# A change to a kernel

A Trainium2 kernel in raw Bass. Each change is traced through the code before it is run; then its result is given, and at the end why.

## The inputs

From the reference program:

~~~python
D_MODEL = 1024
BATCH = 1
SEQ = 512
DEPTH = 2
N_A_LAYERS = DEPTH // 2
N_B_LAYERS = DEPTH - N_A_LAYERS
LRU_WIDTH = D_MODEL
LRU_BLOCKS = 8
LRU_BLOCK_W = LRU_WIDTH // LRU_BLOCKS
CONV_W = 4
LRU_C = 8.0
N_HEADS = 8
HEAD_DIM = D_MODEL // N_HEADS // 2
V_DIM = 2 * HEAD_DIM
QK_WIDTH = N_HEADS * 2 * HEAD_DIM
V_WIDTH = N_HEADS * V_DIM
D_FF = 4 * D_MODEL
Q_BLOCK = 128
NORM_EPS = 1e-6
SUBLN_EPS = 1e-5
kernel_name = "hawk_yoco_diff_attention_trunk"
_drawn_inputs = setup_inputs
def setup_inputs(seed: int = 0) -> dict:
    key = jax.random.key(seed)
    ks = jax.random.split(key, 24)
    f32 = jnp.float32
    nA, nB = N_A_LAYERS, N_B_LAYERS
    res_scale = (2.0 * DEPTH) ** -0.5
    def nrm(k, shape, fan_in, extra=1.0):
        return jax.random.normal(k, shape, f32) * (fan_in ** -0.5) * extra
    def gain(k, shape):
        return 1.0 + 0.02 * jax.random.normal(k, shape, f32)
    a0 = jax.random.uniform(ks[0], (nA, LRU_WIDTH), f32, 0.9, 0.999)
    s0 = a0 ** (1.0 / LRU_C)
    a_lambda = jnp.log(s0) - jnp.log1p(-s0)
    return {
        "x": jax.random.normal(ks[1], (BATCH, SEQ, D_MODEL), f32),
        "a_norm": gain(ks[2], (nA, D_MODEL)),
        "a_w_in": nrm(ks[3], (nA, D_MODEL, 2 * LRU_WIDTH), D_MODEL),
        "a_b_in": 0.01 * jax.random.normal(ks[4], (nA, 2 * LRU_WIDTH), f32),
        "a_conv_w": nrm(ks[5], (nA, CONV_W, LRU_WIDTH), CONV_W),
        "a_conv_b": 0.01 * jax.random.normal(ks[6], (nA, LRU_WIDTH), f32),
        "a_gate_w": nrm(ks[7], (nA, 2, LRU_BLOCKS, LRU_BLOCK_W, LRU_BLOCK_W), LRU_BLOCK_W),
        "a_gate_b": 0.01 * jax.random.normal(ks[8], (nA, 2, LRU_WIDTH), f32),
        "a_lambda": a_lambda,
        "a_w_out": nrm(ks[9], (nA, LRU_WIDTH, D_MODEL), LRU_WIDTH, res_scale),
        "kv_norm": gain(ks[10], (D_MODEL,)),
        "w_kv": nrm(ks[11], (D_MODEL, QK_WIDTH + V_WIDTH), D_MODEL),
        "b_norm": gain(ks[12], (nB, D_MODEL)),
        "b_w_q": nrm(ks[13], (nB, D_MODEL, QK_WIDTH), D_MODEL),
        "b_lam": 0.1 * jax.random.normal(ks[14], (nB, 4, HEAD_DIM), f32),
        "b_subln": gain(ks[15], (nB, V_DIM)),
        "b_w_o": nrm(ks[16], (nB, V_WIDTH, D_MODEL), V_WIDTH, res_scale),
        "mlp_norm": gain(ks[17], (DEPTH, D_MODEL)),
        "mlp_w1": nrm(ks[18], (DEPTH, D_MODEL, D_FF), D_MODEL),
        "mlp_w2": nrm(ks[19], (DEPTH, D_FF, D_MODEL), D_FF, res_scale),
        "final_norm": gain(ks[20], (D_MODEL,)),
    }
def setup_inputs(seed=0):
    import zlib
    import numpy as np
    out = dict(_drawn_inputs(seed))
    spreads = {}
    factors = {'a_norm': 8.0,
     'a_b_in': 3.252,
     'a_conv_b': 3.303,
     'a_gate_b': 8.0,
     'kv_norm': 26.019,
     'b_norm': 25.632,
     'b_subln': 64.0,
     'mlp_norm': 10.268,
     'final_norm': 8.734,
     'b_lam': 4.408}
    for name, (base, spread) in spreads.items():
        noise = np.random.default_rng([zlib.crc32(name.encode()), seed]).standard_normal(out[name].shape)
        drawn = base * np.exp(spread * noise) if base else spread * noise
        out[name] = __import__('jax').numpy.asarray(drawn.astype(out[name].dtype))
    for name, factor in factors.items():
        out[name] = (out[name] * factor).astype(out[name].dtype)
    return out
~~~

## The kernel

This version passes the check below. Parts that the changes do not touch are left out, as marked.

~~~python
import math
from contextlib import ExitStack
import numpy as np
import concourse.bass as bass
from concourse import mybir
P = 128
D = 1024
S = 512
NCH = D // P
HEADS = 8
HEAD_DIM = D // HEADS // 2
V_DIM = 2 * HEAD_DIM
D_FF = 4 * D
GROUPS = D_FF // D
CONV_W = 4
TILE = NCH * P
QB = S // P
NORM_EPS = 1e-6
SUBLN_EPS = 1e-5
LRU_C = 8.0
LAM_INIT = 0.8 - 0.6 * math.exp(-0.3)
GELU_C = math.sqrt(2.0 / math.pi)
GELU_CUBIC = 0.044715
SLOPE_0 = 2.0 ** (-8.0 / HEADS)
MASKED = 3.0e38
T_XB = 0
T_YB = T_XB + NCH
T_OUT = T_YB + NCH
T_MLP0 = T_OUT + NCH
T_V = T_MLP0 + 2 * NCH * GROUPS
T_KQ = T_V + NCH
T_O = T_KQ + 2 * HEADS
T_MLP1 = T_O + NCH
TILES = T_MLP1 + 2 * NCH * GROUPS
O_A = 0
O_Y = O_A + NCH
O_M0 = O_Y + NCH
O_U0 = O_M0 + NCH
O_KV = O_U0 + NCH * GROUPS
O_Q = O_KV + NCH
O_ATT = O_Q + NCH
O_M1 = O_ATT + NCH
O_U1 = O_M1 + NCH
N_A, N_M0, N_KV, N_M1, N_FINAL = range(5)
COLS = {}
# ... lines 46 to 48 left out
                  ("mlp_norm", 2 * NCH), ("final_norm", NCH), ("subln", 1)):
    COLS[_name] = _at
    _at += _n
NCOLS = _at
BANK_COLS, BANK_STATS = 6, 7
BANK_GATES = ((4, 5), (6, 7))
BANK_SCORES, BANK_T, BANK_O = 2, 6, 7
RING = 4
XC = 4
WARM_UP = 4
RAWS = 2
OPEN = 3
POOL_LO = range(RING, T_OUT)
DECAY_AT = {0: range(0, 4), 1: range(4, 8)}
SQRT_AT = 1
SCAN_AT = {2: (0, 1), 3: (2, 3), 4: (4, 5), 5: (6, 7)}
GATED_AT = {2: (0, 1), 3: (2, 3), 4: (4,), 5: (5,), 6: (6,), 7: (7,)}
SPLIT_AT = {2: T_OUT + 1, 3: T_OUT + 2, 6: T_OUT + 3}
POOL_OUT = (2, 5)
DVE_OUT = (0, 1, 3, 4, 6, 7)
def at(first, i, per):
    return first if i is None else i * per + first
def build(nc, x_t, weights, gate_weights, vectors, lam_vecs, out_t):
    F32 = mybir.dt.float32
    F32R = mybir.dt.float32r
    ACT = mybir.ActivationFunctionType
    ALU = mybir.AluOpType
    keep = ExitStack()
    with keep:
        def sb(name, shape, dt, stack=keep):
            return stack.enter_context(nc.sbuf_tensor(name, shape, dt))
        def sem(name):
            return keep.enter_context(nc.semaphore(name))
# ... lines 82 to 108 left out
        PAD = CONV_W - 1
        xb_pad = [flat_v[:, 3 * S + i * (S + PAD):3 * S + (i + 1) * (S + PAD)] for i in range(2)]
        GW = 2 * NCH * P
# ... lines 112 to 125 left out
        sub = sb("sub", [P, 3, S], F32)
# ... lines 127 to 134 left out
        ps = keep.enter_context(nc.psum_tensor("ps", [P, 8, S], F32))
# ... lines 136 to 142 left out
        tile_done = sem("tile_done")
# ... lines 144 to 188 left out
        sub_guess = sem("sub_guess")
        sub_rstd = sem("sub_rstd")
# ... lines 191 to 198 left out
        def col(name, n=0):
            c = COLS[name] + n
            return vec[:, c:c + 1]
        class Own:
            def __init__(self, eng, s):
                self.eng, self.s, self.n, self.i, self.per = eng, s, 0, None, 0
            def step(self, ins):
                ins.then_inc(self.s, 1)
                self.n += 1
            def wait(self):
                self.eng.wait_ge(self.s, at(self.n, self.i, self.per))
            def enter(self, i, per):
                self.i, self.per, self.first = i, per, self.n
            def leave(self, times):
                assert self.n == self.first + self.per, (self.n, self.first, self.per)
                self.i, self.n = None, self.first + self.per * times
# ... lines 215 to 217 left out
            def load(t, slot):
                sp.dma_start(w_raw[:, slot, :], weights[t]).then_inc(raw_in[slot], 16)
# ... lines 220 to 238 left out
        def _(pool):
# ... lines 240 to 247 left out
            def accumulate(n, chunks=NCH):
                for m in range(chunks):
                    pool.wait_ge(sq_done, n * NCH + m + 1)
                    if n * NCH + m:
                        pool.wait_ge(acc_done, n * NCH + m)
                    if m == 0:
                        nc.gpsimd.tensor_copy(acc[:, :], work[:, 0, :]).then_inc(acc_done, 1)
                    else:
                        nc.gpsimd.tensor_tensor(acc[:, :], acc[:, :], work[:, m % 2, :],
                                                ALU.add).then_inc(acc_done, 1)
            def newton(v, guess, guess_sq, result, done):
                own.step(nc.gpsimd.tensor_tensor(guess_sq, guess_sq, v, ALU.mult))
                own.wait()
                n = guess_sq.shape[1]
                own.step(nc.gpsimd.tensor_tensor(guess_sq, three_halves[:, 0:n], guess_sq,
                                                 ALU.subtract))
                own.wait()
                nc.gpsimd.tensor_tensor(result, guess, guess_sq, ALU.mult).then_inc(done, 1)
            def split_lo(t):
                pool.wait_ge(whi_done, t + 1)
                nc.gpsimd.tensor_tensor(w_lo[:, t % RING, :], w_raw[:, t % RAWS, :],
                                        w_hi[:, t % RING, :], ALU.subtract).then_inc(wlo_done, 1)
            def gated_input(m):
                pool.wait_ge(gates_act, m + 1)
                nc.gpsimd.tensor_tensor(lru_x[:, m, :], lru_x[:, m, :], xc[m % XC],
                                        ALU.mult).then_inc(ix_done, 1)
# ... lines 274 to 282 left out
            for c in range(NCH):
# ... lines 284 to 286 left out
                nc.gpsimd.tensor_scalar(lru_r[:, c, :], lru_r[:, c, :], -1.0, 1.0,
                                        ALU.mult, ALU.add).then_inc(lru_a, 1)
            split_lo(T_OUT - 1)
            for c in range(NCH):
# ... lines 291 to 299 left out
            own.step(nc.gpsimd.iota(bias[:, :], pattern=[[-1, S]], base=S - P, channel_multiplier=1,
                                    allow_small_or_imprecise_dtypes=True))
            own.wait()
            nc.gpsimd.affine_select(out=ident[:, :], in_=ident[:, :], compare_op=ALU.not_equal,
                                    fill=1.0, base=0, pattern=[[-1, P]],
                                    channel_multiplier=1).then_inc(consts_done, 1)
            own.step(nc.gpsimd.affine_select(out=bias[:, :], in_=bias[:, :], compare_op=ALU.is_ge,
                                             fill=MASKED, base=S - P, pattern=[[-1, S]],
                                             channel_multiplier=1))
            own.wait()
            nc.gpsimd.tensor_scalar(bias[:, :], bias[:, :], SLOPE_0, 0.0, ALU.mult,
                                    ALU.add).then_inc(consts_done, 1)
            accumulate(N_KV)
            def head_values(h, i, p):
                if i is not None or h >= 2:
                    pool.wait_ge(att_mm, at(h - 1, i, 2))
                src = value[:, :, h * P:(h + 1) * P] if i is None else \
                    value[:, :, bass.ds(i * (2 * P) + h * P, P)]
                nc.gpsimd.tensor_copy(value_h[:, p, :, :], src).then_inc(value_done, 1)
            def sub_newton(h, i):
                pool.wait_ge(sub_guess, at(h + 1, i, 2))
                newton(sub[:, 0, :], sub[:, 1, :], sub[:, 2, :], sub[:, 2, :], sub_rstd)
            pool.wait_ge(bank_read, T_KQ)
            head_values(0, None, 0)
            head_values(1, None, 1)
            with pool.Fori(0, (HEADS - 2) // 2) as i:
                own.enter(i, 4)
                for k in range(2):
                    head_values(2 + k, i, k)
                    sub_newton(k, i)
                own.leave((HEADS - 2) // 2)
            sub_newton(HEADS - 2, None)
            sub_newton(HEADS - 1, None)
            accumulate(N_M1)
            accumulate(N_FINAL, NCH - 1)
            pool.wait_ge(rstd_done, N_FINAL + 2)
            for m in POOL_OUT:
                pool.wait_ge(gained, m + 1)
                nc.gpsimd.tensor_tensor(att[:, m, :], att[:, m, :], rstd[:, :],
                                        ALU.mult).then_inc(out_pool, 1)
        @block.scalar
        def _(act):
            own = Own(act, act_own)
            def split_hi(t, i=None, per=0):
                if i is None and t >= TILES:
                    return
                act.wait_ge(raw_in[t % RAWS], at(16 * (t // RAWS + 1), i, 16 * per // RAWS))
                if i is not None or t >= RING:
                    act.wait_ge(tile_done, at(t - RING + 1, i, per))
                nc.scalar.activation(w_hi[:, t % RING, :], w_raw[:, t % RAWS, :],
                                     ACT.Copy).then_inc(whi_done, 1)
            def operand_hi(dst, m, gain):
                nc.scalar.activation(dst[:, m, :], x[:, m, :], ACT.Copy,
                                     scale=gain).then_inc(ohi_done, 1)
            def square(n, m):
                k = n * NCH + m
                if k >= 2:
                    act.wait_ge(acc_done, k - 1)
                nc.scalar.activation(work[:, m % 2, :], x[:, m, :], ACT.Square).then_inc(sq_done, 1)
            def guess(g, psum, scale, eps, ln_done, exp_done):
                nc.scalar.activation(g, psum, ACT.Ln, scale=scale, bias=eps_col[:, eps:eps + 1]
                                     ).then_inc(ln_done[0], 1)
                act.wait_ge(*ln_done)
                nc.scalar.activation(g, g, ACT.Exp, scale=-0.5).then_inc(exp_done, 1)
            def norm_guess(n):
                act.wait_ge(stats_done, n + 1)
                k = n + (n > N_KV)
                guess(work[:, 3, :], ps[:, BANK_STATS, :], 1.0 / D, 0, (ln_done, k + 1), guess_done)
                if n == N_KV:
                    guess(cols[:, 1, :], ps[:, BANK_COLS, 0:QB], 1.0 / D, 0, (ln_done, k + 2),
                          guess_done)
# ... lines 371 to 391 left out
            def xb_bias(m):
                act.wait_ge(bank_read, T_XB + m + 1)
                if m >= 2:
                    act.wait_ge(conv_done, m - 1)
                nc.scalar.activation(xb_pad[m % 2][:, PAD:], zr[m % 2], ACT.Identity,
                                     bias=col("b_in", m)).then_inc(xb_done, 1)
            def gate_sigmoids(m):
                act.wait_ge(gates_mm, m + 1)
                bank_r, bank_i = BANK_GATES[m % 2]
                nc.scalar.activation(lru_r[:, m, :], ps[:, bank_r, :], ACT.Sigmoid,
                                     bias=col("gate_b", m))
                nc.scalar.activation(lru_x[:, m, :], ps[:, bank_i, :], ACT.Sigmoid,
                                     bias=col("gate_b", NCH + m)).then_inc(gates_act, 1)
# ... lines 405 to 415 left out
            def gated_hi(c):
                act.wait_ge(hs_done, c + 1)
                nc.scalar.activation(u_hi[:, c, :], lru_v[:, c, :], ACT.Copy).then_inc(ohi_done, 1)
            def y_squared(m):
                act.wait_ge(bank_read, T_YB + m + 1)
                if m == 0:
                    act.wait_ge(gwlo_done, 1)
                nc.scalar.activation(gelu[:, m, :], work[:, m % 2, :], ACT.Identity,
                                     bias=col("b_in", NCH + m)).then_inc(y_done, 1)
                act.wait_ge(y_done, m + 1)
                if m >= 2:
                    act.wait_ge(gelu_done, m - 1)
                nc.scalar.activation(work[:, 2 + m % 2, :], gelu[:, m, :],
                                     ACT.Square).then_inc(ysq_done, 1)
            y_squared(0)
            for m in range(NCH):
# ... lines 432 to 438 left out
                for c in DECAY_AT.get(m, ()):
                    own.step(nc.scalar.activation(lru_v[:, c, :], lru_r[:, c, :], ACT.Tanh,
                                                  scale=small[:, 8, c:c + 1]))
                    own.wait()
                    nc.scalar.activation(lru_r[:, c, :], lru_r[:, c, :], ACT.Exp,
                                         scale=small[:, 9, c:c + 1]).then_inc(lru_exp, 1)
# ... lines 445 to 455 left out
                if m == SQRT_AT:
                    split_hi(T_OUT - 1)
                if m == SQRT_AT:
                    for c in range(NCH):
                        act.wait_ge(lru_q, c + 1)
                        nc.scalar.activation(lru_v[:, c, :], lru_v[:, c, :], ACT.Sqrt,
                                             scale=-1.0).then_inc(sqrt_done, 1)
                    split_hi(T_OUT)
                if m in SPLIT_AT:
                    split_hi(SPLIT_AT[m])
            gated_hi(NCH - 1)
            nc.scalar.preload_act_table_set("natural_log_exp_and_others")
            def residual_step(t, n, gains):
                for m in range(NCH):
                    act.wait_ge(bank_read, t + m + 1)
                    if gains is not None:
                        operand_hi(h_hi, m, col(gains[0], gains[1] + m))
                    square(n, m)
                    split_hi(t + m + RING)
            residual_step(T_OUT, N_M0, ("mlp_norm", 0))
            def mlp_up(t0, o0, i, norm=None):
                per = 2 * NCH
                for m in range(NCH):
                    if m == 0 and norm is not None:
                        split_hi(t0 + RING)
                        norm_guess(norm)
                    act.wait_ge(bank_read, at(t0 + m + 1, i, per))
                    nc.scalar.activation(work[:, 2 + m % 2, :], work[:, m % 2, :],
                                         ACT.Square).then_inc(sq_u_done, 1)
                    act.wait_ge(sq_u_done, at(o0 + m + 1, i, NCH))
                    nc.scalar.activation(u_hi[:, m, :], work[:, 2 + m % 2, :],
                                         ACT.Copy).then_inc(ohi_done, 1)
                    if m or norm is None:
                        split_hi(t0 + m + RING, i, per)
            def mlp(layer, t0, n_stats, n, gains):
                first_u = layer * NCH * GROUPS
                mlp_up(t0, first_u, None, n_stats)
                with act.Fori(0, GROUPS - 1) as i:
                    for m in range(NCH):
                        split_hi(t0 + NCH + m + RING, i, 2 * NCH)
                    mlp_up(t0 + 2 * NCH, first_u + NCH, i)
                residual_step(t0 + (2 * GROUPS - 1) * NCH, n, gains)
# ... lines 498 to 507 left out
            def exps(h, i, j):
                a = QB * h + j
                n = (QB - j) * P
                act.wait_ge(scores_read, at(2 * a + 2, i, 4 * QB))
                for c in range(2):
                    ins = nc.scalar.activation(prob[:, j % 2, c, 0:n], prob[:, j % 2, c, 0:n], ACT.Exp,
                                               scale=-1.0, bias=neg_min[:, j % 2, c:c + 1],
                                               accum_out=total[:, j % 2, c:c + 1])
                ins.then_inc(exp_done, 1)
            def transposed(h, i, j):
                a = QB * h + j
                qb = QB - 1 - j
                act.wait_ge(trans_mm, at(a + 1, i, 2 * QB))
                if j == 0 and (i is not None or h > 0):
                    act.wait_ge(att_mm, at(h, i, 2))
                nc.scalar.activation(
                    prob_t[:, 0:qb + 1, qb * P:(qb + 1) * P],
                    ps[:, BANK_T, 0:(qb + 1) * P].rearrange("p (b q) -> p b q", q=P),
                    ACT.Copy).then_inc(trans_read, 1)
            def att_out(h, i):
                act.wait_ge(att_mm, at(h + 1, i, 2))
                if i is not None or h > 0:
                    act.wait_ge(att_done, at(h, i, 2))
                nc.scalar.activation(o_raw[:, :], ps[:, BANK_O, :], ACT.Copy)
                nc.scalar.activation(sub[:, 0, :], ps[:, BANK_O, :], ACT.Square).then_inc(att_read, 1)
            def sub_guess_of(h, i):
                act.wait_ge(sub_mm, at(h + 1, i, 2))
                own.step(nc.scalar.activation(sub[:, 0, :], ps[:, BANK_O, :], ACT.Copy,
                                              scale=0.5 / V_DIM, bias=0.5 * SUBLN_EPS))
                own.wait()
                nc.scalar.activation(sub[:, 1, :], sub[:, 0, :], ACT.Ln, scale=2.0
                                     ).then_inc(sub_read, 1)
                act.wait_ge(sub_read, at(h + 1, i, 2))
                own.step(nc.scalar.activation(sub[:, 1, :], sub[:, 1, :], ACT.Exp, scale=-0.5))
                own.wait()
                nc.scalar.activation(sub[:, 2, :], sub[:, 1, :], ACT.Square).then_inc(sub_guess, 1)
            def attended_hi(m):
                act.wait_ge(att_done, m + 1)
                nc.scalar.activation(u_hi[:, m, :], att[:, m, :], ACT.Copy).then_inc(ohi_done, 1)
            def head(h, i, first=False, last=False):
                t = T_KQ + 2 * h + 2
                if not first:
                    att_out(h - 1, i)
                exps(h, i, 0)
                exps(h, i, 1)
                if last:
                    for m in range(HEADS - 2):
                        attended_hi(m)
                if not first:
                    sub_guess_of(h - 1, i)
                exps(h, i, 2)
                transposed(h, i, 0)
                if not last:
                    split_hi(t + RING, i, 4)
                exps(h, i, 3)
                for j in range(1, QB):
                    transposed(h, i, j)
                if not last:
                    split_hi(t + 1 + RING, i, 4)
            head(0, None, first=True)
            with act.Fori(0, (HEADS - 2) // 2) as i:
                own.enter(i, 4)
                head(1, i)
                head(2, i)
                own.leave((HEADS - 2) // 2)
            head(HEADS - 1, None, last=True)
            att_out(HEADS - 1, None)
            sub_guess_of(HEADS - 1, None)
            attended_hi(HEADS - 2)
            attended_hi(HEADS - 1)
            residual_step(T_O, N_M1, ("mlp_norm", NCH))
            mlp(1, T_MLP1, N_M1, N_FINAL, None)
            for m in range(NCH - 1):
                nc.scalar.activation(att[:, m, :], x[:, m, :], ACT.Copy,
                                     scale=col("final_norm", m)).then_inc(gained, 1)
            norm_guess(N_FINAL)
            m = NCH - 1
            nc.scalar.activation(att[:, m, :], x[:, m, :], ACT.Copy,
                                 scale=col("final_norm", m)).then_inc(gained, 1)
        @block.vector
        def _(dve):
            own = Own(dve, dve_own)
            def split_lo(t, i=None, per=0):
                if i is None and t >= TILES:
                    return
                dve.wait_ge(whi_done, at(t + 1, i, per))
                nc.vector.tensor_tensor(w_lo[:, t % RING, :], w_raw[:, t % RAWS, :],
                                        w_hi[:, t % RING, :], ALU.subtract).then_inc(wlo_done, 1)
            def operand_lo(dst_lo, dst_hi, m, gain, o):
                dve.wait_ge(ohi_done, o + 1)
                nc.vector.scalar_tensor_tensor(out=dst_lo[:, m, :], in0=x[:, m, :], scalar=gain,
                                               in1=dst_hi[:, m, :], op0=ALU.mult,
                                               op1=ALU.subtract).then_inc(olo_done, 1)
            dve.wait_ge(vec_in, 16)
            lam = vec[:, COLS["lambda"]:COLS["lambda"] + NCH]
            own.step(nc.vector.tensor_scalar(small[:, 7, :], lam, -1.0, None, ALU.mult))
            own.wait()
            nc.vector.tensor_tensor(small[:, 0, :], lam, small[:, 7, :], ALU.max).then_inc(decay_done, 1)
            for m in range(NCH):
# ... lines 607 to 613 left out
            def newton(psum, v, g, tmp, result, k):
                dve.wait_ge(ln_done, k + 1)
                own.step(nc.vector.tensor_scalar(v, psum, -0.5 / D, -0.5 * NORM_EPS, ALU.mult, ALU.add))
                dve.wait_ge(guess_done, k + 1)
                own.wait()
                own.step(nc.vector.tensor_tensor(tmp, g, v, ALU.mult))
                own.wait()
                own.step(nc.vector.tensor_tensor(tmp, tmp, g, ALU.mult))
                own.wait()
                nc.vector.scalar_tensor_tensor(out=result, in0=tmp, scalar=1.5, in1=g, op0=ALU.add,
                                               op1=ALU.mult).then_inc(rstd_done, 1)
                dve.wait_ge(rstd_done, k + 1)
            def norm_newton(n):
                k = n + (n > N_KV)
                newton(ps[:, BANK_STATS, :], work[:, 2, :], work[:, 3, :], work[:, 1, :], rstd[:, :], k)
                if n == N_KV:
                    newton(ps[:, BANK_COLS, 0:QB], cols[:, 0, :], cols[:, 1, :], cols[:, 2, :],
                           rstd_col[:, :], k + 1)
# ... lines 632 to 660 left out
            def branch(m):
                t = T_XB + m
                dve.wait_ge(tile_done, t + 1)
                if m >= 2:
                    dve.wait_ge(xb_done, m - 1)
                nc.vector.tensor_tensor(zr[m % 2], ps[:, t % RING, :], rstd[:, :],
                                        ALU.mult).then_inc(bank_read, 1)
# ... lines 668 to 693 left out
            def gelu_gate(m):
                dve.wait_ge(tanh_done, m + 1)
                nc.vector.scalar_tensor_tensor(
                    out=gelu[:, m, :], in0=work[:, 2 + m % 2, :], scalar=1.0, in1=gelu[:, m, :],
                    op0=ALU.add, op1=ALU.mult).then_inc(gelu_done, 1)
            def recurrence(c):
                dve.wait_ge(bx_done, c + 1)
                dve.wait_ge(lru_a, c + 1)
                own.step(nc.vector.tensor_tensor_scan(
                    lru_v[:, c, :], lru_r[:, c, :], lru_x[:, c, :], 0.0, ALU.mult, ALU.add))
            def gated(c):
                own.wait()
                dve.wait_ge(gelu_done, c + 1)
                nc.vector.scalar_tensor_tensor(out=lru_v[:, c, :], in0=lru_v[:, c, :], scalar=0.5,
                                               in1=gelu[:, c, :], op0=ALU.mult,
                                               op1=ALU.mult).then_inc(hs_done, 1)
            def y_scaled(m):
                t = T_YB + m
                dve.wait_ge(tile_done, t + 1)
                if m >= 2:
                    dve.wait_ge(y_done, m - 1)
                nc.vector.tensor_tensor(work[:, m % 2, :], ps[:, t % RING, :], rstd[:, :],
                                        ALU.mult).then_inc(bank_read, 1)
            y_scaled(0)
            for m in range(NCH):
                dve.wait_ge(ysq_done, m + 1)
                nc.vector.scalar_tensor_tensor(
                    out=work[:, 2 + m % 2, :], in0=work[:, 2 + m % 2, :], scalar=1.0 / GELU_CUBIC,
                    in1=gelu[:, m, :], op0=ALU.add, op1=ALU.mult).then_inc(arg_done, 1)
                if m < NCH - 1:
                    y_scaled(m + 1)
                for c in DECAY_AT.get(m, ()):
                    dve.wait_ge(lru_exp, c + 1)
                    own.step(nc.vector.scalar_tensor_tensor(
                        out=lru_r[:, c, :], in0=lru_r[:, c, :], scalar=1.0, in1=lru_v[:, c, :],
                        op0=ALU.add, op1=ALU.mult))
                    own.wait()
                    nc.vector.scalar_tensor_tensor(
                        out=lru_v[:, c, :], in0=lru_r[:, c, :], scalar=-2.0, in1=lru_r[:, c, :],
                        op0=ALU.add, op1=ALU.mult).then_inc(lru_q, 1)
                for c in SCAN_AT.get(m, ()):
                    recurrence(c)
                if m == SQRT_AT + 1:
                    dve.wait_ge(wlo_done, T_OUT)
                    split_lo(T_OUT)
                gelu_gate(m)
                for c in GATED_AT.get(m, ()):
                    gated(c)
                if m in SPLIT_AT and SPLIT_AT[m] < T_OUT + RING - 1:
                    split_lo(SPLIT_AT[m])
            dve.wait_ge(olo_done, O_Y + NCH - 1)
            dve.wait_ge(ohi_done, O_Y + NCH)
            nc.vector.tensor_tensor(u_lo[:, NCH - 1, :], lru_v[:, NCH - 1, :], u_hi[:, NCH - 1, :],
                                    ALU.subtract).then_inc(olo_done, 1)
            def residual_step(t, o0, gains):
                for m in range(NCH):
                    dve.wait_ge(tile_done, t + m + 1)
                    nc.vector.tensor_tensor(x[:, m, :], x[:, m, :], ps[:, (t + m) % RING, :],
                                            ALU.add).then_inc(bank_read, 1)
                    split_lo(t + m + RING - 1)
                    if gains is not None:
                        operand_lo(h_lo, h_hi, m, col(gains[0], gains[1] + m), o0 + m)
            residual_step(T_OUT, O_M0, ("mlp_norm", 0))
            def mlp_up(t0, u0, o0, i, norm=None):
                per = 2 * NCH
                for m in range(NCH):
                    t = t0 + m
                    if m == 0 and norm is not None:
                        split_lo(t + RING - 1)
                        norm_newton(norm)
                    dve.wait_ge(tile_done, at(t + 1, i, per))
                    if u0 + m >= 2:
                        dve.wait_ge(sq_u_done, at(u0 + m - 1, i, NCH))
                    nc.vector.scalar_tensor_tensor(
                        out=work[:, m % 2, :], in0=ps[:, t % RING, :], scalar=0.0, in1=rstd[:, :],
                        op0=ALU.max, op1=ALU.mult).then_inc(bank_read, 1)
                    if m or norm is None:
                        split_lo(t + RING - 1, i, per)
                    dve.wait_ge(ohi_done, at(o0 + m + 1, i, NCH))
                    nc.vector.tensor_tensor(u_lo[:, m, :], work[:, 2 + m % 2, :], u_hi[:, m, :],
                                            ALU.subtract).then_inc(olo_done, 1)
            def mlp(layer, t0, n_stats, o_next, gains):
                u0 = layer * NCH * GROUPS
                o0 = O_U1 if layer else O_U0
                mlp_up(t0, u0, o0, None, n_stats)
                with dve.Fori(0, GROUPS - 1) as i:
                    for m in range(NCH):
                        t = t0 + NCH + m
                        dve.wait_ge(tile_done, at(t + 1, i, 2 * NCH))
                        nc.vector.tensor_tensor(x[:, m, :], x[:, m, :], ps[:, t % RING, :],
                                                ALU.add).then_inc(bank_read, 1)
                        split_lo(t + RING - 1, i, 2 * NCH)
                    mlp_up(t0 + 2 * NCH, u0 + NCH, o0 + NCH, i)
                residual_step(t0 + (2 * GROUPS - 1) * NCH, o_next, gains)
            mlp(0, T_MLP0, N_M0, O_KV, ("kv_norm", 0))
            dve.wait_ge(lam_loaded, 16)
            for k in range(2):
                nc.vector.tensor_tensor_reduce(
                    out=lam_tmp[:, :], in0=lam_in[:, 2 * k * HEAD_DIM:(2 * k + 1) * HEAD_DIM],
                    in1=lam_in[:, (2 * k + 1) * HEAD_DIM:(2 * k + 2) * HEAD_DIM], scale=1.0, scalar=0.0,
                    op0=ALU.mult, op1=ALU.add, accum_out=lam_s[:, k:k + 1]).then_inc(lam_prod, 1)
                dve.wait_ge(lam_prod, k + 1)
            dve.wait_ge(lam_exp, 1)
            own.step(nc.vector.tensor_tensor(lam_s[:, 4:5], lam_s[:, 3:4], lam_s[:, 2:3], ALU.subtract))
            own.wait()
            own.step(nc.vector.tensor_scalar(lam_s[:, 5:6], lam_s[:, 4:5], LAM_INIT, None, ALU.subtract))
            own.step(nc.vector.tensor_scalar(lam_s[:, 6:7], col("subln"), 1.0 - LAM_INIT, None, ALU.mult))
            own.wait()
            neg_lam, sub_gain = lam_s[:, 5:6], lam_s[:, 6:7]
            for half in range(2):
                for s in range(4):
# ... lines 805 to 807 left out
                    if m == 0:
                        norm_newton(N_KV)
                dve.wait_ge(tile_done, T_V + 4 * half + 4)
                for tok in range(QB):
                    nc.vector.tensor_scalar(value[:, tok, half * S:(half + 1) * S],
                                            ps[:, 4 * half + tok, :], rstd_col[:, tok:tok + 1], None,
                                            ALU.mult).then_inc(bank_read, 1)
            def key(h, i):
                t = T_KQ + 2 * h
                dve.wait_ge(tile_done, at(t + 1, i, 4))
                nc.vector.tensor_tensor(kq[:, h % 2, 0, :], ps[:, 0, :], rstd[:, :],
                                        ALU.mult).then_inc(bank_read, 1)
                split_lo(t + RING - 1, i, 4)
            def query(h, i):
                t = T_KQ + 2 * h + 1
                dve.wait_ge(tile_done, at(t + 1, i, 4))
                nc.vector.scalar_tensor_tensor(out=kq[:, h % 2, 1, :], in0=ps[:, 1, :],
                                               scalar=-HEAD_DIM ** -0.5, in1=rstd[:, :], op0=ALU.mult,
                                               op1=ALU.mult).then_inc(bank_read, 1)
                split_lo(t + RING - 1, i, 4)
            def biased(h, i, j):
                a = QB * h + j
                n = (QB - j) * P
                dve.wait_ge(scores_mm, at(a + 1, i, 2 * QB))
                if i is not None or a >= 2:
                    dve.wait_ge(trans_mm, at(a - 1, i, 2 * QB))
                nc.vector.memset(absorb[:, j % 2:j % 2 + 1], 0.0)
                for c in range(2):
                    nc.vector.tensor_tensor_reduce(
                        out=prob[:, j % 2, c, 0:n], in0=ps[:, BANK_SCORES + 2 * (j % 2) + c, 0:n],
                        in1=bias[:, S - n:S], scale=1.0, scalar=MASKED, op0=ALU.add, op1=ALU.min,
                        accum_out=neg_min[:, j % 2, c:c + 1]).then_inc(scores_read, 1)
            def combined(h, i, j):
                a = QB * h + j
                n = (QB - j) * P
                s = j % 2
                dve.wait_ge(exp_done, at(a + 1, i, 2 * QB))
                own.step(nc.vector.reciprocal(inv[:, s, :], total[:, s, :]))
                own.wait()
                own.step(nc.vector.tensor_tensor(inv_lam[:, s:s + 1], inv[:, s, 1:2], neg_lam, ALU.mult))
                own.wait()
                own.step(nc.vector.tensor_scalar(prob[:, s, 1, 0:n], prob[:, s, 1, 0:n],
                                                 inv_lam[:, s:s + 1], None, ALU.mult))
                own.wait()
                nc.vector.scalar_tensor_tensor(out=prob[:, s, 0, 0:n], in0=prob[:, s, 0, 0:n],
                                               scalar=inv[:, s, 0:1], in1=prob[:, s, 1, 0:n],
                                               op0=ALU.mult, op1=ALU.add).then_inc(prob_done, 1)
            def normed(h, i):
                dve.wait_ge(sub_rstd, at(h + 1, i, 2))
                dst = att[:, h, :] if i is None else \
                    att[:, bass.ds(i * 2 + h, 1), :].rearrange("p o s -> p (o s)")
                nc.vector.scalar_tensor_tensor(out=dst, in0=o_raw[:, :], scalar=sub_gain,
                                               in1=sub[:, 2, :], op0=ALU.mult,
                                               op1=ALU.mult).then_inc(att_done, 1)
            OWN_PER_HEAD = 3 * QB + 1
            def attended_lo(m):
                dve.wait_ge(ohi_done, O_ATT + m + 1)
                nc.vector.tensor_tensor(u_lo[:, m, :], att[:, m, :], u_hi[:, m, :],
                                        ALU.subtract).then_inc(olo_done, 1)
            def head(h, i, first=False, last=False):
                biased(h, i, 0)
                biased(h, i, 1)
                combined(h, i, 0)
                if last:
                    for m in range(HEADS - 2):
                        attended_lo(m)
                biased(h, i, 2)
                combined(h, i, 1)
                if not last:
                    key(h + 1, i)
                biased(h, i, 3)
                dve.wait_ge(scores_read, at(2 * QB * (h + 1), i, 4 * QB))
                own.step(nc.vector.tensor_scalar(bias[:, :], bias[:, :], 0.5, None, ALU.mult))
                combined(h, i, 2)
                combined(h, i, 3)
                if not last:
                    query(h + 1, i)
                if not first:
                    normed(h - 1, i)
            key(0, None)
            query(0, None)
            dve.wait_ge(consts_done, 3)
            head(0, None, first=True)
            with dve.Fori(0, (HEADS - 2) // 2) as i:
                own.enter(i, 2 * OWN_PER_HEAD)
                head(1, i)
                head(2, i)
                own.leave((HEADS - 2) // 2)
            head(HEADS - 1, None, last=True)
            attended_lo(HEADS - 2)
            normed(HEADS - 1, None)
            attended_lo(HEADS - 1)
            residual_step(T_O, O_M1, ("mlp_norm", NCH))
            mlp(1, T_MLP1, N_M1, None, None)
            norm_newton(N_FINAL)
            for n, m in enumerate(DVE_OUT):
                dve.wait_ge(gained, m + 1)
                ins = nc.vector.tensor_tensor(att[:, m, :], att[:, m, :], rstd[:, :], ALU.mult)
                ins.then_inc(out_dve, 1)
        @block.tensor
        def _(pe):
            def passes(bank, slot, hi, lo, k, parts=(0, 1, 2)):
                ws = slice(k * P, (k + 1) * P)
                pairs = ((w_hi, hi), (w_hi, lo), (w_lo, hi))
                for n in parts:
                    w, o = pairs[n]
                    ins = nc.tensor.matmul(ps[:, bank, :], w[:, slot, ws], o[:, k, :],
                                           start=(k == 0 and n == 0), stop=(k == NCH - 1 and n == 2))
                return ins
            def tile_starts(t, free, i=None, per=0):
                pe.wait_ge(wlo_done, at(t + 1, i, per))
                if i is not None or free > 0:
                    pe.wait_ge(bank_read, at(free, i, per))
            def tile(t, hi, lo, o=None, i=None, per=0, o_per=0):
                tile_starts(t, t - RING + 1, i, per)
                for k in range(NCH):
                    if o is not None:
                        pe.wait_ge(olo_done, at(o + k + 1, i, o_per))
                    ins = passes(t % RING, t % RING, hi, lo, k)
                ins.then_inc(tile_done, 1)
            def open_tiles(t0, n, hi, lo, o):
                for k in range(NCH):
                    for t in range(t0, t0 + n):
                        if k == 0:
                            tile_starts(t, t - RING + 1)
                        pe.wait_ge(olo_done, o + k + 1)
                        ins = passes(t % RING, t % RING, hi, lo, k)
                        if k == NCH - 1:
                            ins.then_inc(tile_done, 1)
            def stats(n):
                final = n == N_FINAL
                pe.wait_ge(acc_done, (n + 1) * NCH - final)
                ins = nc.tensor.matmul(ps[:, BANK_STATS, :], ones[:, :], acc[:, :], start=True,
                                       stop=not final)
                if final:
                    pe.wait_ge(sq_done, (n + 1) * NCH)
                    ins = nc.tensor.matmul(ps[:, BANK_STATS, :], ones[:, :], work[:, 1, :],
                                           start=False, stop=True)
                if n == N_KV:
                    for tok in range(QB):
                        ins = nc.tensor.matmul(ps[:, BANK_COLS, tok:tok + 1],
                                               acc[:, tok * P:(tok + 1) * P], ones[:, 0:1],
                                               start=True, stop=True)
                ins.then_inc(stats_done, 1)
# ... lines 952 to 979 left out
            def mlp(t0, o_h, o_u, n):
                per = 2 * NCH
                for m in range(NCH):
                    tile(t0 + m, h_hi, h_lo, o_h if m == 0 else None)
                    if m == 0:
                        stats(n)
                def down(first_t, first_o, i):
                    for m in range(NCH):
                        tile(first_t + m, u_hi, u_lo, first_o if m == 0 else None, i, per, NCH)
                with pe.Fori(0, GROUPS - 1) as i:
                    down(t0 + NCH, o_u, i)
                    for m in range(NCH):
                        tile(t0 + per + m, h_hi, h_lo, None, i, per)
                down(t0 + per * GROUPS - NCH, o_u + (GROUPS - 1) * NCH, None)
# ... lines 994 to 1014 left out
            def kq_part(h, i, part):
                which, quarter = divmod(part, 4)
                t = T_KQ + 2 * h + which
                if quarter == 0:
                    tile_starts(t, t - 1 if h else T_V + 4, i, 4)
                for k in (2 * quarter, 2 * quarter + 1):
                    if which == 0:
                        ins = passes(0, t % RING, h_hi, h_lo, k)
                    else:
                        ins = passes(1, t % RING, u_hi, u_lo, k)
                if quarter == 3:
                    ins.then_inc(tile_done, 1)
# ... lines 1027 to 1040 left out
            def transposes(h, i, j):
                a = QB * h + j
                qb = QB - 1 - j
                pe.wait_ge(prob_done, at(a + 1, i, 2 * QB))
                if i is not None or a >= 1:
                    pe.wait_ge(trans_read, at(a, i, 2 * QB))
                for kb in range(qb + 1):
                    ks = slice(kb * P, (kb + 1) * P)
                    ins = nc.tensor.transpose(ps[:, BANK_T, ks], prob[:, j % 2, 0, ks], ident[:, :])
                ins.then_inc(trans_mm, 1)
            def attend(h, i):
                pe.wait_ge(trans_read, at(QB * (h + 1), i, 2 * QB))
                pe.wait_ge(value_done, at(h + 1, i, 2))
                if i is not None or h > 0:
                    pe.wait_ge(sub_read, at(h, i, 2))
                for kb in range(QB):
                    ins = nc.tensor.matmul(ps[:, BANK_O, kb * P:S], value_h[:, h % 2, kb, :],
                                           prob_t[:, kb, kb * P:S], start=(kb == 0),
                                           stop=(kb == QB - 1), skip_group_check=True)
                ins.then_inc(att_mm, 1)
            def sub_sum(h, i):
                pe.wait_ge(att_read, at(h + 1, i, 2))
                nc.tensor.matmul(ps[:, BANK_O, :], ones[:, :], sub[:, 0, :], start=True,
                                 stop=True).then_inc(sub_mm, 1)
            def head(h, i, first=False, last=False):
                def part(n):
                    if not last:
                        kq_part(h + 1, i, n)
                    elif n % 4 < 3:
                        t = T_O + n // 4
                        if n % 4 == 0:
                            tile_starts(t, T_O)
                        for k in (2 * (n % 4), 2 * (n % 4) + 1):
                            pe.wait_ge(olo_done, O_ATT + k + 1)
                            passes(t % RING, t % RING, u_hi, u_lo, k)
                scores(h, i, 0)
                scores(h, i, 1)
                part(0)
                part(1)
                if not first:
                    sub_sum(h - 1, i)
                scores(h, i, 2)
                part(2)
                transposes(h, i, 0)
                part(3)
                scores(h, i, 3)
                part(4)
                transposes(h, i, 1)
                part(5)
                transposes(h, i, 2)
                part(6)
                transposes(h, i, 3)
                part(7)
                attend(h, i)
# ... lines 1095 to 1097 left out
            for part in range(4, 8):
                kq_part(0, None, part)
            pe.wait_ge(bank_read, T_KQ)
            pe.wait_ge(consts_done, 3)
            head(0, None, first=True)
            with pe.Fori(0, (HEADS - 2) // 2) as i:
                head(1, i)
                head(2, i)
            head(HEADS - 1, None, last=True)
            sub_sum(HEADS - 1, None)
            pe.wait_ge(olo_done, O_ATT + HEADS - 1)
            for t in (T_O, T_O + 1):
                passes(t % RING, t % RING, u_hi, u_lo, HEADS - 2)
            for t in range(T_O + 2, T_O + OPEN):
                tile_starts(t, T_O)
                for k in range(HEADS - 1):
                    passes(t % RING, t % RING, u_hi, u_lo, k)
            pe.wait_ge(olo_done, O_ATT + HEADS)
            for t in range(T_O, T_O + OPEN):
                passes(t % RING, t % RING, u_hi, u_lo, HEADS - 1).then_inc(tile_done, 1)
            for m in range(OPEN, NCH):
                tile(T_O + m, u_hi, u_lo)
            mlp(T_MLP1, O_M1, O_U1, N_M1)
            stats(N_FINAL)
def kernel(**inputs):
    import concourse.bacc as bacc
    from concourse.bass_utils import run_bass_kernel_spmd
    a = {k: np.asarray(v) for k, v in inputs.items()}
    def by_output(w):
        n = w.shape[1] // P
        return w.reshape(NCH, P, n, P).transpose(2, 1, 0, 3).reshape(n, P, TILE)
    def by_input(w):
        return w.reshape(4, 2, P, S).transpose(0, 2, 1, 3).reshape(4, P, TILE)
    def mlp(layer):
        for g in range(GROUPS):
            yield by_output(a["mlp_w1"][layer][:, g * D:(g + 1) * D])
            yield by_output(a["mlp_w2"][layer][g * D:(g + 1) * D])
# ... lines 1135 to 1140 left out
    def columns(v):
        return np.asarray(v).reshape(-1, P).T
# ... lines 1143 to 1155 left out
    args = [nc.dram_tensor(n, v.shape, f32, kind="ExternalInput").ap() for n, v in arrays.items()]
    out = nc.dram_tensor("y_t", [NCH, P, S], f32, kind="ExternalOutput").ap()
# ... lines 1158 to 1162 left out
~~~

## The check

Each version is built for the chip and then run in the instruction-level simulator with its race detector on. The run must end, and the outputs must be finite and agree with the reference within bounds. A version can fail by a data race, a semaphore race, a deadlock, NaN or inf, wrong values, a read of memory that it has not written, or a refusal by the build. The simulator fills memory that was never written with NaN and refuses most reads of bytes that still belong to an earlier tile.

## Change 1, to the kernel above

~~~diff
--- before.py
+++ after.py
@@ -58,6 +58,7 @@
 WARM_UP = 4
 RAWS = 2
 OPEN = 3
+OPEN_ATT = 4
 POOL_LO = range(RING, T_OUT)
 DECAY_AT = {0: range(0, 4), 1: range(4, 8)}
 SQRT_AT = 1
@@ -329,7 +330,6 @@
                     sub_newton(k, i)
                 own.leave((HEADS - 2) // 2)
             sub_newton(HEADS - 2, None)
-            sub_newton(HEADS - 1, None)
             accumulate(N_M1)
             accumulate(N_FINAL, NCH - 1)
             pool.wait_ge(rstd_done, N_FINAL + 2)
@@ -546,12 +546,16 @@
                 nc.scalar.activation(u_hi[:, m, :], att[:, m, :], ACT.Copy).then_inc(ohi_done, 1)
             def head(h, i, first=False, last=False):
                 t = T_KQ + 2 * h + 2
+                if last:
+                    act.wait_ge(tile_done, T_O)
+                    for m in range(4):
+                        attended_hi(m)
                 if not first:
                     att_out(h - 1, i)
                 exps(h, i, 0)
                 exps(h, i, 1)
                 if last:
-                    for m in range(HEADS - 2):
+                    for m in range(4, HEADS - 2):
                         attended_hi(m)
                 if not first:
                     sub_guess_of(h - 1, i)
@@ -817,7 +821,6 @@
                 dve.wait_ge(tile_done, at(t + 1, i, 4))
                 nc.vector.tensor_tensor(kq[:, h % 2, 0, :], ps[:, 0, :], rstd[:, :],
                                         ALU.mult).then_inc(bank_read, 1)
-                split_lo(t + RING - 1, i, 4)
             def query(h, i):
                 t = T_KQ + 2 * h + 1
                 dve.wait_ge(tile_done, at(t + 1, i, 4))
@@ -865,26 +868,31 @@
                 nc.vector.tensor_tensor(u_lo[:, m, :], att[:, m, :], u_hi[:, m, :],
                                         ALU.subtract).then_inc(olo_done, 1)
             def head(h, i, first=False, last=False):
+                if last:
+                    for m in range(3):
+                        attended_lo(m)
                 biased(h, i, 0)
                 biased(h, i, 1)
                 combined(h, i, 0)
                 if last:
-                    for m in range(HEADS - 2):
+                    for m in range(3, HEADS - 2):
                         attended_lo(m)
                 biased(h, i, 2)
                 combined(h, i, 1)
                 if not last:
                     key(h + 1, i)
+                combined(h, i, 2)
                 biased(h, i, 3)
                 dve.wait_ge(scores_read, at(2 * QB * (h + 1), i, 4 * QB))
                 own.step(nc.vector.tensor_scalar(bias[:, :], bias[:, :], 0.5, None, ALU.mult))
-                combined(h, i, 2)
                 combined(h, i, 3)
                 if not last:
+                    split_lo(T_KQ + 2 * (h + 1) + RING - 1, i, 4)
                     query(h + 1, i)
                 if not first:
                     normed(h - 1, i)
             key(0, None)
+            split_lo(T_KQ + RING - 1)
             query(0, None)
             dve.wait_ge(consts_done, 3)
             head(0, None, first=True)
@@ -895,6 +903,13 @@
                 own.leave((HEADS - 2) // 2)
             head(HEADS - 1, None, last=True)
             attended_lo(HEADS - 2)
+            dve.wait_ge(sub_guess, HEADS)
+            own.step(nc.vector.tensor_tensor(sub[:, 2, :], sub[:, 2, :], sub[:, 0, :], ALU.mult))
+            own.wait()
+            own.step(nc.vector.tensor_scalar(sub[:, 2, :], sub[:, 2, :], -1.0, 1.5, ALU.mult, ALU.add))
+            own.wait()
+            nc.vector.tensor_tensor(sub[:, 2, :], sub[:, 1, :], sub[:, 2, :],
+                                    ALU.mult).then_inc(sub_rstd, 1)
             normed(HEADS - 1, None)
             attended_lo(HEADS - 1)
             residual_step(T_O, O_M1, ("mlp_norm", NCH))
@@ -1108,14 +1123,14 @@
             pe.wait_ge(olo_done, O_ATT + HEADS - 1)
             for t in (T_O, T_O + 1):
                 passes(t % RING, t % RING, u_hi, u_lo, HEADS - 2)
-            for t in range(T_O + 2, T_O + OPEN):
+            for t in range(T_O + 2, T_O + OPEN_ATT):
                 tile_starts(t, T_O)
                 for k in range(HEADS - 1):
                     passes(t % RING, t % RING, u_hi, u_lo, k)
             pe.wait_ge(olo_done, O_ATT + HEADS)
-            for t in range(T_O, T_O + OPEN):
+            for t in range(T_O, T_O + OPEN_ATT):
                 passes(t % RING, t % RING, u_hi, u_lo, HEADS - 1).then_inc(tile_done, 1)
-            for m in range(OPEN, NCH):
+            for m in range(OPEN_ATT, NCH):
                 tile(T_O + m, u_hi, u_lo)
             mlp(T_MLP1, O_M1, O_U1, N_M1)
             stats(N_FINAL)
~~~

### Trace

1. The diff, in order.
- `OPEN_ATT = 4` is a new constant; `OPEN` stays 3.
- Pool: `sub_newton(HEADS - 1, None)` is removed (`sub`, `sub_guess`, `sub_rstd`).
- Act `head`, last: waits `tile_done >= T_O`, runs `attended_hi(0..3)` before `att_out(6)`, then 4 and 5 after `exps` 1 (`u_hi`, `ohi_done`).
- DVE `key`: loses its `split_lo` (`w_lo`, `wlo_done`).
- DVE `head`: `attended_lo(0..2)` go first when last; `combined 2` moves ahead of `biased 3`; `split_lo` moves to just before `query`. `split_lo(T_KQ + RING - 1)` is issued after `key(0)`.
- DVE tail: the head 7 Newton step on `sub`, incrementing `sub_rstd`.
- PE tail: the open attention tiles become 4 (banks 0 to 3, ring slots 0 to 3).

2. Constants. T_OUT = 16, T_MLP0 = 24, T_V = 24 + 64 = 88, T_KQ = 96, T_O = 112, T_MLP1 = 120, TILES = 184. 112 % 4 = 0, so tiles 112 to 115 take banks and slots 0 to 3.

3. Removed Pool step and its replacement. `sub_rstd` gets seven Pool increments (heads 0 to 6) and one from DVE. Can the wait for 8 in `normed(7)` be met otherwise? DVE passes `normed(6)`, which needs 7, in `head(7)` before its own increment, so the eighth is the only one remaining. Data: act writes `sub[:, 0]` = 0.5(mean + eps), `sub[:, 1]` = guess, `sub[:, 2]` = guess squared, then increments `sub_guess`; DVE waits for 8. It forms g²v, then 1.5 - g²v, then g times that. This agrees with Pool's `newton` formula, and each dependent pair has an `own.wait()`. The operands are full-partition SBUF fp32, legal on VectorE. This closes.

4. Early `attended_hi`. Is `u_hi` still being read by the query tiles? `kq_part` with `which == 1` reads `u_hi`, and the last such tile is 111, closed by part 7 in PE `head(6)`, giving `tile_done` 112. The new `act.wait_ge(tile_done, T_O)` needs exactly 112. `attended_hi(3)` needs `att_done` 4, from `normed(3)` in DVE `head(4)`; `attended_hi(5)` needs 6, from `normed(5)` in `head(6)`. DVE reaches those before `head(7)`. `attended_lo(0..2)` wait `ohi_done` O_ATT + 1..3, each after the 112, so `u_lo` is also free. PE head 6 does not depend on act's head 7. No cycle arises here.

5. The reordered DVE head, for h = 0, a middle h and 6. `combined(h,2)` waits `exp_done` 4h + 3; act's `exps(h,2)` follows `biased(h,2)`, which is earlier on DVE, and, for h > 0, `sub_guess_of(h-1)`, which waits on `sub_sum`, issued by PE before scores 2. It overwrites `prob` slot 0, whose former reader, transposes 0, was already awaited in `biased(h,2)`. `biased(h,3)` waits for transposes 1, which needs `prob_done` from `combined(h,1)`, still earlier on DVE, and PE part 4 before it. Part 4 starts tile T_KQ + 2h + 3, needing `wlo_done` T_KQ + 2h + 4: that low half is split in the previous head (or after `key(0)`), before `query(h)`. Its `bank_read` need, T_KQ + 2h + 2, is `query(h)`. Closed. `biased(h,3)` writes slot 1, and `combined 2` uses slot 0. Each head still makes 13 own steps, so `own.leave` holds.

6. Moved `split_lo`. In head h it handles T_KQ + 2h + 5, then `query(h + 1)` handles T_KQ + 2h + 6. The order is still rising by one: key 0 gives 99, query 0 gives 100, head 0 gives 101 and 102, ..., head 6 gives T_KQ + 17 = 113 and T_KQ + 18 = 114. The high half it reads comes from act's head h - 1 end, so no forward wait appears. For h = 6 the loop's `at` arithmetic with per 4 agrees: in Fori trip 2, h = 2 gives 96 + 6 + 3 + 8 = 113. The SP load waits are left out, and no verdict rests on them.

7. Opening a fourth tile. Banks 2 and 3 were score banks: does anything still read them? PE has passed transposes 3 of head 7, which needs `combined(7,3)`, after all `biased` reads on DVE. That concern closes with `pe.wait_ge(prob_done, ...)`.

8. What does `tile_starts(115, T_O)` need? It waits `wlo_done >= 116` and `bank_read >= 112`. The second is met after `query(7)`. For the first, the count of `wlo_done` must include the low split of tile 115. By step 6 the loop and heads stop at 114, so the count is 115. Head 7 is `last`, so it issues neither `split_lo` nor `query`. Act does make the high half of 115, in head 6 (`split_hi(t + 1 + RING)`: 110 + 1 + 4), but that increments only `whi_done`. Pool's printed splits end with `split_lo(T_OUT - 1)`, and `POOL_LO` ends at 15.

9. Who splits 115 then? `residual_step(T_O, O_M1, ...)` on DVE, m = 0: `split_lo(t + m + RING - 1)` = 112 + 3 = 115. In front of it stand `dve.wait_ge(tile_done, 113)` and the addition reading bank 0. So `wlo_done` 116 comes only after `tile_done` 113.

10. Where is `tile_done` 113 incremented? In the PE tail's loop `for t in range(T_O, T_O + OPEN_ATT)`, `passes(..., HEADS - 1).then_inc(tile_done, 1)` for t = 112. That loop is after the loop `for t in range(T_O + 2, T_O + OPEN_ATT)` in the same PE stream. For t = 114 the wait is 115, met; for t = 115 it is 116. PE stands at that wait and never issues the closing pass of tile 112. DVE, after `attended_lo(7)`, stands at `tile_done >= 113`. With three open tiles the largest wait was 115, which was just available; the fourth passes it by one.

11. Could another increment break the cycle? Act's `residual_step` waits `bank_read` 113, itself after DVE's addition. Pool waits in `accumulate(N_M1)` for `sq_done`, from act. Every engine is held, and each awaited event sits behind PE's wait.

12. Weighing. The Newton move, early `u_hi`/`u_lo` writes and the reordered heads are closed by their waits. The fourth open tile forms a PE to DVE to PE cycle on `wlo_done` and `tile_done`, independent of timing, and nothing earlier in the run is found broken. The forecast is a hang at the attention output tiles.

Verdict before the run: it deadlocks (chance of passing: 3 in 100).

### Result

The version deadlocked.

~~~text
DeadlockException: Deadlock detected!
simulate(): machine quiescent with 19 timeline(s) still parked — deadlock:
  core 0 I-1297: parked on SemWait { wait: SyncWait { sync_type: semaphore, id: 116, ant_name: Some("bank_read"), wait_mode: sem_ge_imm, wait_value: Some(113), wait_reg: None }, receive_overhead_ns: 8 }
  core 0 I-2746: parked on SemWait { wait: SyncWait { sync_type: semaphore, id: 115, ant_name: Some("tile_done"), wait_mode: sem_ge_imm, wait_value: Some(113), wait_reg: None }, receive_overhead_ns: 7 }
[cut]
~~~

## Trying a fix

Steps 8 to 11 found this. The message shows `tile_done` >= 113, DVE's wait in `residual_step(T_O, ...)`, and `bank_read` >= 113, act's wait behind it; PE's `wlo_done` >= 116 is not shown, as the list is cut. Tile 115's low split must move before `tile_done` 113.

~~~diff
--- before.py
+++ after.py
@@ -755,5 +755,6 @@
                     nc.vector.tensor_tensor(x[:, m, :], x[:, m, :], ps[:, (t + m) % RING, :],
                                             ALU.add).then_inc(bank_read, 1)
-                    split_lo(t + m + RING - 1)
+                    if t + m != T_O:
+                        split_lo(t + m + RING - 1)
                     if gains is not None:
                         operand_lo(h_lo, h_hi, m, col(gains[0], gains[1] + m), o0 + m)
@@ -903,4 +904,5 @@
                 own.leave((HEADS - 2) // 2)
             head(HEADS - 1, None, last=True)
+            split_lo(T_O + RING - 1)
             attended_lo(HEADS - 2)
             dve.wait_ge(sub_guess, HEADS)
~~~

DVE now splits 115 after `head(HEADS - 1, ...)`, needing only `whi_done` 116 from act's head 6. That high split waited for `tile_done` 112, so slot 3's last reader, tile 111, has finished. The skipped call keeps one increment per tile; no other `residual_step` reaches `t + m` = 112, and 116 follows at m = 1. The remaining risks are SP's left-out load waits and a fault in later tiles that the hang hid; both look small. Chance of passing: 90 in 100.

The patched version passed the check.

The run confirms that the hang is gone and that no later fault shows in the simulator; the patched version was not run on a chip. The patch cures the fault: tile 115 is split once, ahead of `attended_lo(HEADS - 2)`, and the rest keep their order. It gives up no part of the change. SP's load waits were left out, and that risk was a guess.

## Why change 1 failed

The rule comes from the code: a wait whose only missing increment lies behind itself, through another engine, is never met, so a chip would hang as well (not run). In the first kernel `OPEN` = 3 protected these lines: the largest wait of the open tiles was 115, and the splits issued by the end of head 6 already met it.

The trace in hindsight. The forecast was right. Steps 8 to 10 decided it, and they hold on a recount: the low splits run 99, 100, then 101 and 102 up to 113 and 114, and the high half of 115 comes from 110 + 1 + 4. Step 6 sets aside left-out SP load waits, and step 8 relies on the printed Pool splits; the pass agrees with both. The patched version keeps the Newton move, the early `u_hi` and `u_lo` writes, the reordered heads and the fourth open tile.

To carry over. When a change opens one more accumulating tile before any is closed, count the weight splits issued by then against the largest `wlo_done` wait, and check that the missing split does not itself wait for one of those tiles to close.
